# A change to a kernel

A Trainium2 kernel in Tile. Each change is traced through the code before it is run; then its result is given, and at the end why.

## The inputs

From the reference program:

~~~python
D_MODEL = 1024
BATCH = 1
SEQ = 512
DEPTH = 1
M_HEADS = 4
M_V_WIDTH = 2 * D_MODEL
M_QK_WIDTH = D_MODEL
M_DV = M_V_WIDTH // M_HEADS
M_DK = M_QK_WIDTH // M_HEADS
M_CHUNK = 128
CONV_K = 4
A_HEADS = D_MODEL // 128
A_DH = 64
A_QK_WIDTH = A_HEADS * 2 * A_DH
A_V_WIDTH = A_HEADS * 2 * A_DH
Q_BLOCK = 128
REL_BUCKETS = 32
REL_MAX_DIST = 128
EPS = 1e-6
SPLITS = (M_QK_WIDTH, M_QK_WIDTH, M_V_WIDTH, M_V_WIDTH, M_V_WIDTH, M_HEADS, M_HEADS,
          A_QK_WIDTH, A_QK_WIDTH, A_V_WIDTH, A_V_WIDTH, D_MODEL, D_MODEL)
N_IN = 3 * M_QK_WIDTH - M_QK_WIDTH + 3 * M_V_WIDTH + 2 * M_HEADS + 2 * A_QK_WIDTH + 2 * A_V_WIDTH + 2 * D_MODEL
kernel_name = "hybrid_mlstm_diffattn_gated_block"
_drawn_inputs = setup_inputs
def setup_inputs(seed: int = 0) -> dict:
    key = jax.random.key(seed)
    ks = jax.random.split(key, 24)
    nrm = jax.random.normal
    f32 = jnp.float32
    x = nrm(ks[0], (BATCH, SEQ, D_MODEL), f32)
    c = nrm(ks[1], (BATCH, D_MODEL), f32)
    norm_g = 1.0 + 0.05 * nrm(ks[2], (DEPTH, D_MODEL), f32)
    w_ada = 0.5 * D_MODEL ** -0.5 * nrm(ks[3], (DEPTH, D_MODEL, 3 * D_MODEL), f32)
    b_ada = 0.02 * nrm(ks[4], (DEPTH, 3 * D_MODEL), f32)
    w_in = D_MODEL ** -0.5 * nrm(ks[5], (DEPTH, D_MODEL, N_IN), f32)
    b_i = 0.1 * nrm(ks[6], (DEPTH, M_HEADS), f32)
    b_f = jnp.linspace(3.0, 6.0, M_HEADS, dtype=f32)[None] + 0.1 * nrm(ks[7], (DEPTH, M_HEADS), f32)
    b_if = jnp.concatenate([b_i, b_f], axis=-1)
    conv_w = CONV_K ** -0.5 * nrm(ks[8], (DEPTH, CONV_K, 2 * M_QK_WIDTH), f32)
    conv_b = 0.02 * nrm(ks[9], (DEPTH, 2 * M_QK_WIDTH), f32)
    mnorm_g = 1.0 + 0.05 * nrm(ks[10], (DEPTH, M_V_WIDTH), f32)
    w_proj_m = M_V_WIDTH ** -0.5 * nrm(ks[11], (DEPTH, M_V_WIDTH, D_MODEL), f32)
    lam_q1 = 0.1 * nrm(ks[12], (DEPTH, A_DH), f32)
    lam_k1 = 0.1 * nrm(ks[13], (DEPTH, A_DH), f32)
    lam_q2 = 0.1 * nrm(ks[14], (DEPTH, A_DH), f32)
    lam_k2 = 0.1 * nrm(ks[15], (DEPTH, A_DH), f32)
    anorm_g = 1.0 + 0.05 * nrm(ks[16], (DEPTH, A_V_WIDTH), f32)
    w_proj_a = A_V_WIDTH ** -0.5 * nrm(ks[17], (DEPTH, A_V_WIDTH, D_MODEL), f32)
    w_out = D_MODEL ** -0.5 * nrm(ks[18], (DEPTH, D_MODEL, D_MODEL), f32)
    rel_bias = 0.5 * nrm(ks[19], (REL_BUCKETS, A_HEADS), f32)
    final_g = 1.0 + 0.05 * nrm(ks[20], (D_MODEL,), f32)
    return {"x": x, "c": c, "norm_g": norm_g, "w_ada": w_ada, "b_ada": b_ada, "w_in": w_in,
            "b_if": b_if, "conv_w": conv_w, "conv_b": conv_b, "mnorm_g": mnorm_g, "w_proj_m": w_proj_m,
            "lam_q1": lam_q1, "lam_k1": lam_k1, "lam_q2": lam_q2, "lam_k2": lam_k2, "anorm_g": anorm_g,
            "w_proj_a": w_proj_a, "w_out": w_out, "rel_bias": rel_bias, "final_g": final_g}
def setup_inputs(seed=0):
    import zlib
    import numpy as np
    out = dict(_drawn_inputs(seed))
    spreads = {}
    factors = {'norm_g': 5.159,
     'b_ada': 4.244,
     'conv_b': 186.133,
     'mnorm_g': 8.0,
     'lam_q1': 8.0,
     'lam_k1': 5.171,
     'lam_q2': 64.0,
     'lam_k2': 8.0,
     'anorm_g': 8.0,
     'rel_bias': 3.319}
    for name, (base, spread) in spreads.items():
        noise = np.random.default_rng([zlib.crc32(name.encode()), seed]).standard_normal(out[name].shape)
        drawn = base * np.exp(spread * noise) if base else spread * noise
        out[name] = __import__('jax').numpy.asarray(drawn.astype(out[name].dtype))
    for name, factor in factors.items():
        out[name] = (out[name] * factor).astype(out[name].dtype)
    return out
~~~

## The kernel

This version passes the check below.

~~~python
import math
from contextlib import ExitStack
import concourse.bass as bass
import concourse.tile as tile
from concourse import mybir
from concourse._compat import with_exitstack
from concourse.masks import make_identity
F32 = mybir.dt.float32
F32R = mybir.dt.float32r
AF = mybir.ActivationFunctionType
ALU = mybir.AluOpType
S = 512
D = 1024
P = 128
NK = D // P
NT = S // P
MH = 4
AH = 8
EPS = 1e-6
LAM_INIT = 0.8 - 0.6 * math.exp(-0.3 * 0)
BIG = 3.0e38
RL = 640
PB = 2
TB = 5
C_QM, C_KM, C_VM, C_OM, C_ZM = 0, 1024, 2048, 4096, 6144
C_IF = 8192
C_QA, C_KA, C_VA, C_ZA, C_GM, C_GA = 8200, 9224, 10248, 11272, 12296, 13320
SM_NG, SM_BA, SM_CW, SM_CB, SM_MG, SM_AG = 0, 8, 32, 96, 112, 128
SM_N = 136
def _granules():
    g = [("F", k) for k in range(NK)]
    for p in range(1, 4):
        g += [("B", C_QA + 256 * p), ("B", C_KA + 256 * p)]
        g += [("A", C_VA + 256 * p, 0), ("A", C_VA + 256 * p, 1)]
        g += [("B", C_QA + 256 * p + 128), ("B", C_KA + 256 * p + 128)]
        g += [("B", C_ZA + 256 * p), ("B", C_ZA + 256 * p + 128)]
    for c in range(8):
        g.append(("B", C_GA + 128 * c))
    for h in range(MH):
        for c in (C_QM, C_KM):
            g += [("B", c + 256 * h), ("B", c + 256 * h + 128)]
        for v in range(2):
            g += [("A", C_VM + 512 * h + 256 * v, 0), ("A", C_VM + 512 * h + 256 * v, 1)]
        g += [("B", C_ZM + 512 * h + 128 * i) for i in range(4)]
        g += [("B", C_OM + 512 * h + 128 * i) for i in range(4)]
    for c in range(8):
        g.append(("B", C_GM + 128 * c))
    return g
GRANULES = _granules()
GIDX = {g: i for i, g in enumerate(GRANULES)}
@with_exitstack
def hybrid_block_kernel(ctx: ExitStack, tc: tile.TileContext, xT, x, c, wada2, wada, win, wif, wpm, wpa, wout,
                        small, lamv, bif, relb, onehot, fing, out):
    nc = tc.nc
    PSUM = bass.MemoryType.PSUM
    const = ctx.enter_context(tc.tile_pool(name="const", bufs=1))
    stg = ctx.enter_context(tc.tile_pool(name="stg", bufs=3))
    sb = ctx.enter_context(tc.tile_pool(name="sb", bufs=1))
    acc = ctx.enter_context(tc.tile_pool(name="acc", bufs=4, space=PSUM))
    core = ctx.enter_context(tc.tile_pool(name="core", bufs=4, space=PSUM))
    dram = ctx.enter_context(tc.tile_pool(name="dram", bufs=1, space=bass.MemoryType.DRAM))
    _n = [0]
    def nm(s):
        _n[0] += 1
        return f"{s}_{_n[0]}"
    def tmp(w=512, dt=F32):
        return sb.tile([P, w], dt, tag="tmp", bufs=TB, name=nm("tmp"))
    def acc_ps():
        return acc.tile([P, 512], F32, tag="acc", name=nm("acc"))
    def core_ps():
        return core.tile([P, 512], F32, tag="core", name=nm("core"))
    def out_ps():
        return core.tile([P, 512], F32, tag="core", name=nm("core"))
    recent = {}
    def copy_r(eng, dst, src, scale=None):
        if eng == "act":
            if scale is None:
                recent["act"] = nc.scalar.copy(dst, src)
            else:
                nc.scalar.activation(dst, src, AF.Copy, scale=scale)
        elif eng == "pool":
            nc.gpsimd.tensor_scalar(dst, src, 1.0 if scale is None else scale, 0.0, ALU.mult, ALU.add)
        else:
            if scale is None:
                nc.vector.tensor_copy(dst, src)
            else:
                nc.vector.tensor_scalar(dst, src, scale, None, ALU.mult)
    def pin(inst, eng):
        tc.add_manual_dep(inst.ins, recent[eng].ins.name,
                          mybir.DependencyInfo(mybir.DependencyClass.NoSync, mybir.DependencyReason.DATA),
                          reason="issue order")
    def split(hi, lo, src, eng="act", scale=None):
        copy_r(eng, hi, src, scale)
        if scale is None:
            recent["dve"] = nc.vector.tensor_tensor(lo, src, hi.bitcast(F32), ALU.subtract)
        else:
            nc.vector.scalar_tensor_tensor(lo, src, scale, hi.bitcast(F32), ALU.mult, ALU.subtract)
    last = [None]
    last_mm = [None]
    def inorder(inst):
        if last[0] is not None:
            tc.add_manual_dep(inst.ins, last[0].ins.name,
                              mybir.DependencyInfo(mybir.DependencyClass.NoSync, mybir.DependencyReason.DATA),
                              reason="issue order")
        last[0] = inst
    def mm3(ps, lhs, rhs, start, stop, head=False, swap=False):
        l, r = ((1, 0), (0, 1)) if swap else ((0, 1), (1, 0))
        a = nc.tensor.matmul(ps, lhs[0], rhs[0], start=start, stop=False)
        b = nc.tensor.matmul(ps, lhs[l[0]], rhs[l[1]], start=False, stop=False)
        c = nc.tensor.matmul(ps, lhs[r[0]], rhs[r[1]], start=False, stop=stop)
        last_mm[0] = c
        if head:
            inorder(a)
            inorder(b)
            inorder(c)
    def load_granule(src):
        raw = stg.tile([P, D], F32, tag="raw", name=nm("raw"))
        nc.sync.dma_start(raw, src)
        return raw
    def split_granule(src):
        raw = load_granule(src)
        hi = stg.tile([P, D], F32R, tag="whi", name=nm("whi"))
        lo = stg.tile([P, D], F32R, tag="wlo", name=nm("wlo"))
        with tc.high_priority():
            split(hi, lo, raw, eng="act")
        return hi, lo
    gens = []
    def tick():
        for g in list(gens):
            if next(g, StopIteration) is StopIteration:
                gens.remove(g)
    def drain():
        while gens:
            tick()
    crow = stg.tile([1, D], F32, tag="raw", name="crow")
    nc.sync.dma_start(crow, c)
    xt = []
    for k in range(NK):
        t = sb.tile([P, S], F32, tag="hp", bufs=16, name=nm("xt"))
        nc.sync.dma_start(t, xT[k])
        xt.append(t)
    sm = const.tile([P, SM_N], F32, name="sm")
    nc.sync.dma_start(sm, small)
    lam4 = sb.tile([P, 384], F32, tag="bt", bufs=3, name="lam4")
    bift = const.tile([MH, 2], F32, name="bift")
    oneh = sb.tile([32, RL], F32, tag="bt", bufs=3, name="oneh")
    relt = const.tile([32, AH], F32, name="relt")
    ident = const.tile([P, P], F32, name="ident")
    make_identity(nc, ident)
    onesf = const.tile([P, P], F32, name="onesf")
    nc.vector.memset(onesf, 1.0)
    ones_w = sb.tile([P, S], F32R, tag="qk", bufs=10, name="ones_w")
    nc.vector.memset(ones_w.bitcast(F32), 1.0)
    ones_r = const.tile([P, P], F32R, name="ones_r")
    nc.vector.tensor_copy(ones_r, onesf)
    epsc = const.tile([P, 1], F32, name="epsc")
    nc.vector.memset(epsc, EPS)
    def rstd(ms_ps, scale, r=None, in_turn=None):
        r = tmp() if r is None else r
        nc.scalar.activation(r, ms_ps, AF.Abs_reciprocal_sqrt, bias=epsc, scale=scale)
        u = tmp()
        act = nc.scalar.activation(u, r, AF.Square)
        a = nc.vector.scalar_tensor_tensor(u, ms_ps, EPS / scale, u, ALU.add, ALU.mult)
        if in_turn is not None:
            recent["act"] = act
            in_turn(a)
        b = nc.vector.scalar_tensor_tensor(r, u, -3.0 / scale, r, ALU.add, ALU.mult)
        if in_turn is not None:
            in_turn(b)
        return r
    def issue_after(inst, earlier):
        tc.add_manual_dep(inst.ins, earlier.ins.name,
                          mybir.DependencyInfo(mybir.DependencyClass.NoSync, mybir.DependencyReason.DATA),
                          reason="issue order")
    def toe(hd):
        nc.sync.dma_start(toe_d[hd], rev_d[hd:hd + 1].to_broadcast([P, RL]))
    def bias_tile(hd):
        if hd + 2 < AH:
            toe(hd + 2)
        bt = sb.tile([P, S], F32, tag="bt", bufs=3, name=nm("bt"))
        flat = toe_d[hd].rearrange("p l -> (p l)")
        v = flat[P - 1:P - 1 + P * (RL - 1)].rearrange("(p l) -> p l", l=RL - 1)[:, 0:S]
        nc.sync.dma_start(bt, v)
        a = nc.gpsimd.affine_select(bt[:, 384:512], bt[:, 384:512], [[-1, P]], ALU.is_ge, BIG, base=0,
                                    channel_multiplier=1)
        issue_after(a, x_done[0])
        return bt
    csl = sb.tile([P, D], F32, tag="v", bufs=2, name="csl")
    csl_done = []
    idle = core_ps()
    def keep_warm(n, after=None):
        for _ in range(n):
            a = nc.tensor.matmul(idle, ones_r, ones_w, start=True, stop=True)
            if after is not None:
                issue_after(a, after)
    crow2 = stg.tile([1, D], F32, tag="raw", name="crow2")
    th_done = nc.scalar.activation(crow2, crow, AF.Tanh, scale=0.5)
    nc.vector.scalar_tensor_tensor(crow, crow2, 1.0, crow, ALU.add, ALU.mult)
    for i in range(2):
        ps = core_ps()
        a = nc.tensor.matmul(ps, onesf[0:1, :], crow[:, i * S:(i + 1) * S], start=True, stop=True)
        csl_done.append(nc.scalar.activation(csl[:, i * S:(i + 1) * S], ps, AF.Copy, scale=0.5))
    keep_warm(2, a)
    mod = const.tile([P, 24], F32, name="mod")
    csl2 = []
    def gate_col(j):
        raw = stg.tile([P, D], F32, tag="raw", name=nm("raw"))
        nc.sync.dma_start(raw, wada[j])
        for i in range(2):
            ws, m = raw[:, i * S:(i + 1) * S], mod[:, 16 + j:17 + j]
            nc.vector.tensor_tensor_reduce(ws, ws, csl2[i], 1.0, 0.0 if i == 0 else m, ALU.mult, ALU.add, m)
    warm = const.tile([P, 1], F32, name="warm")
    before = nc.scalar.activation(warm, epsc, AF.Abs_reciprocal_sqrt)
    issue_after(before, th_done)
    xsum = [sb.tile([P, S], F32, tag="z", bufs=8, name=nm("xsum")) for _ in range(2)]
    for k in range(NK):
        i, start = (0, k == 0) if k < 5 else (1, k == 5)
        sq = xsum[i] if start else tmp()
        a = nc.scalar.activation(sq, xt[k], AF.Square, scale=1.0 / 32)
        issue_after(a, before)
        if k == 5:
            for b in csl_done:
                issue_after(b, a)
        if not start:
            x_sum = nc.vector.tensor_add(xsum[i], xsum[i], sq)
    x_done = [None, None]
    mod_last = [x_sum]
    def in_turn(a):
        issue_after(a, mod_last[0])
        mod_last[0] = a
    wa = [None] * NK
    def mod_load(k):
        if k % 3 < 2:
            wa[k] = sb.tile([P, 2, D], F32, tag="p", bufs=PB, name=nm("wa"))
        else:
            wa[k] = sb.tile([P, 2, D], F32, tag="sw", name=nm("wa"))
        nc.sync.dma_start(wa[k], wada2[k])
    def mod_parts(k):
        for j in range(2):
            in_turn(nc.vector.tensor_tensor_reduce(wa[k][:, j, :], wa[k][:, j, :], csl, 1.0, 0.0, ALU.mult, ALU.add,
                                                   mod[:, 8 * j + k:8 * j + k + 1]))
        m, b = (t[:, 0:16].rearrange("p (a b) -> p b a", b=8)[:, k, :] for t in (mod, mod_b))
        in_turn(nc.vector.tensor_add(m, m, b))
    ngh = const.tile([P, NK], F32, name="ngh")
    in_turn(nc.vector.tensor_scalar(ngh, sm[:, SM_NG:SM_NG + NK], -0.5, None, ALU.mult))
    mod_b = const.tile([P, 24], F32, name="mod_b")
    in_turn(nc.vector.tensor_copy(mod_b, sm[:, SM_BA:SM_BA + 24]))
    in_turn(nc.vector.tensor_scalar(mod_b[:, 8:16], mod_b[:, 8:16], 1.0, None, ALU.add))
    ps = core_ps()
    for i in range(2):
        nc.tensor.matmul(ps, onesf, xsum[i], start=(i == 0), stop=(i == 1))
    rx = sb.tile([P, S], F32, tag="z", bufs=8, name="rx")
    mod_load(0)
    mod_parts(0)
    first_raw = load_granule(win[GIDX[("F", 0)]])
    rstd(ps, 1.0, rx, in_turn)
    def x_gain(k):
        return nc.scalar.activation(xt[k], xt[k], AF.Copy, scale=ngh[:, k:k + 1])
    x_gain(0)
    x_gain(1)
    nc.sync.dma_start(oneh, onehot)
    nc.sync.dma_start(relt, relb)
    toe_d = dram.tile([AH, P, RL], F32, name="toe_d")
    rev = sb.tile([AH, RL], F32, tag="bt", bufs=3, name="rev")
    rev_copy = []
    for (a, b) in ((0, 512), (512, RL)):
        ps = core_ps()
        m = nc.tensor.matmul(ps[0:AH, 0:b - a], relt, oneh[:, a:b], start=True, stop=True)
        rev_copy.append(nc.scalar.activation(rev[:, a:b], ps[0:AH, 0:b - a], AF.Copy, scale=-1.0))
    keep_warm(12, m)
    rev_d = dram.tile([AH, RL], F32, name="rev_d")
    nc.scalar.dma_start(rev_d, rev)
    h_hi = const.tile([P, NK, S], F32R, name="h_hi")
    h_lo = const.tile([P, NK, S], F32R, name="h_lo")
    def proj_b(col):
        hi, lo = split_granule(win[GIDX[("B", col)]])
        ps = acc_ps()
        for k in range(NK):
            ksl = slice(k * P, (k + 1) * P)
            mm3(ps, (hi[:, ksl], lo[:, ksl]), (h_hi[:, k, :], h_lo[:, k, :]), k == 0, k == NK - 1)
        recent["pe"] = last_mm[0]
        return ps
    def mm_v(pss, k, w):
        for t in range(NT):
            o = pss[t // 2][:, (t % 2) * 256:(t % 2) * 256 + 256]
            tsl = slice(t * P, (t + 1) * P)
            mm3(o, (h_hi[:, k, tsl], h_lo[:, k, tsl]), w, t % 2 == 0 and k == 0, t % 2 == 1 and k == NK - 1)
    def evac_v(pss):
        v = sb.tile([P, 2, NT, 256], F32R, tag="v", bufs=2, name=nm("v"))
        vh, vl = v[:, 0], v[:, 1]
        for i in range(2):
            split(vh[:, 2 * i:2 * i + 2, :].rearrange("p a b -> p (a b)"),
                  vl[:, 2 * i:2 * i + 2, :].rearrange("p a b -> p (a b)"), pss[i])
        return vh, vl
    def proj_v(col, half, pss):
        hi, lo = split_granule(win[GIDX[("A", col, half)]])
        for kk in range(4):
            wsl = slice(kk * 256, kk * 256 + 256)
            mm_v(pss, half * 4 + kk, (hi[:, wsl], lo[:, wsl]))
        v = evac_v(pss) if half else None
        tick()
        return v
    def qk_tile():
        return sb.tile([P, S], F32R, tag="qk", bufs=10, name=nm("qk"))
    def silu2(ps):
        t = tmp()
        nc.scalar.activation(t, ps, AF.Tanh, scale=0.5)
        z = sb.tile([P, S], F32, tag="z", bufs=8, name=nm("z"))
        nc.vector.scalar_tensor_tensor(z, t, 1.0, ps, ALU.add, ALU.mult)
        return z
    KOFF = {0: 0, 1: 512, 3: 896, 2: 1152}
    QOFF = [0, 128, 384, 768]
    LO, HI = slice(0, 64), slice(64, 128)
    def evac_qa(ps):
        q = []
        for m, (a, b) in enumerate(((LO, HI), (HI, LO))):
            t = qk_tile()
            nc.scalar.activation(t[a], ps[a], AF.Copy, scale=-0.125)
            nc.vector.scalar_tensor_tensor(t[b], ps[a], -0.125, t[a].bitcast(F32), ALU.mult, ALU.subtract)
            q.append(t)
        return q
    def evac_ka(ps):
        kh, kl = [], qk_tile()
        for a, b in ((LO, HI), (HI, LO)):
            t = qk_tile()
            nc.scalar.copy(t[a], ps[a])
            nc.scalar.copy(t[b], ps[a])
            nc.vector.tensor_tensor(kl[a], ps[a], t[a].bitcast(F32), ALU.subtract)
            kh.append(t)
        return kh, kl
    ha = [None] * AH
    za = [None] * AH
    va = [None] * AH
    def hp_tiles():
        return (sb.tile([P, S], F32R, tag="hp", bufs=16, name=nm("hh")),
                sb.tile([P, S], F32R, tag="hp", bufs=16, name=nm("hl")))
    live = {"p": 0, "sw": 0}
    def attn_head(hd, q, k):
        while live["p"] == PB:
            yield
        live["p"] += 1
        bt = bias_tile(hd)
        vs = slice((hd % 2) * P, (hd % 2) * P + P)
        pt = sb.tile([P, 2, 1280], F32, tag="p", bufs=PB, name=nm("pt"))
        mn = sb.tile([P, NT, 2], F32, tag="mn", bufs=3, name=nm("mn"))
        ls = sb.tile([P, NT, 2], F32, tag="ls", bufs=3, name=nm("ls"))
        kh, kl = k
        yield
        for qb in range(NT):
            w = P * (qb + 1)
            wn = max(w, 256)
            qs = slice(qb * P, qb * P + P)
            for m, a in enumerate((LO, HI)):
                ps = core_ps()[:, 0:wn]
                inorder(nc.tensor.matmul(ps, q[m][:, qs], kh[m][:, 0:wn], start=True, stop=False))
                inorder(nc.tensor.matmul(ps, q[m][a, qs], kl[a, 0:wn], start=False, stop=True))
                pp = pt[:, m, QOFF[qb]:QOFF[qb] + w]
                nc.vector.tensor_tensor_reduce(pp, ps[:, 0:w], bt[:, S - w:S], 1.0, BIG, ALU.add, ALU.min,
                                               mn[:, qb, m:m + 1])
                nc.scalar.activation(pp, pp, AF.Exp, scale=-1.0, bias=mn[:, qb, m:m + 1],
                                     accum_out=ls[:, qb, m:m + 1])
            if qb > 0:
                yield
        nc.vector.reciprocal(ls, ls)
        nc.vector.tensor_scalar(ls[:, :, 1], ls[:, :, 1], nlam, None, ALU.mult)
        for qb in range(NT):
            w = P * (qb + 1)
            p1 = pt[:, 0, QOFF[qb]:QOFF[qb] + w]
            p2 = pt[:, 1, QOFF[qb]:QOFF[qb] + w]
            nc.scalar.activation(p2, p2, AF.Copy, scale=ls[:, qb, 1:2])
            nc.vector.scalar_tensor_tensor(p1, p1, ls[:, qb, 0:1], p2, ALU.mult, ALU.add)
        yield
        while live["sw"]:
            yield
        live["sw"] = 1
        sw = sb.tile([P, 2, 1408], F32R, tag="sw", name=nm("sw"))
        ah, al = sw[:, 0, :], sw[:, 1, :]
        nc.gpsimd.memset(sw[:, :, 896:1024].bitcast(F32), 0.0)
        for kbs, o0 in (((0,), KOFF[0]), ((1,), KOFF[1]), ((3, 2), KOFF[3] + P)):
            ps = core_ps()
            n = 0
            for kb in kbs:
                for qb in range(kb, NT):
                    o = QOFF[qb] + kb * P
                    inorder(nc.tensor.transpose(ps[:, n:n + P], pt[:, 0, o:o + P], ident))
                    n += P
            split(ah[:, o0:o0 + n], al[:, o0:o0 + n], ps[:, 0:n])
        live["p"] -= 1
        yield
        ps = out_ps()
        for kb in range(NT):
            c0 = min(kb, 2) * P
            a = slice(KOFF[kb], KOFF[kb] + S - c0)
            mm3(ps[:, c0:S], (va[hd][0][:, kb, vs], va[hd][1][:, kb, vs]), (ah[:, a], al[:, a]),
                kb == 0, kb == NT - 1, head=True)
        live["sw"] = 0
        o_t = sb.tile([P, S], F32, tag="z", bufs=8, name=nm("o"))
        nc.scalar.copy(o_t, ps)
        sq = tmp()
        nc.scalar.activation(sq, ps, AF.Square)
        sh, sl = tmp(dt=F32R), tmp(dt=F32R)
        split(sh, sl, sq, eng="dve")
        yield
        ps = out_ps()
        inorder(nc.tensor.matmul(ps, ones_r, sh, start=True, stop=False))
        inorder(nc.tensor.matmul(ps, ones_r, sl, start=False, stop=True))
        r = rstd(ps, 1.0 / 128)
        nc.vector.tensor_mul(o_t, o_t, r)
        while za[hd] is None:
            yield
        z = za[hd]
        nc.vector.scalar_tensor_tensor(z, o_t, agc[:, hd:hd + 1], z, ALU.mult, ALU.mult)
        ha[hd] = hp_tiles()
        split(ha[hd][0], ha[hd][1], z, eng="dve")
    acol = const.tile([P, NT * MH], F32, name="acol")
    me_d = dram.tile([MH, 2 * S], F32, name="me_d")
    def if_gates():
        wraw = stg.tile([P, D], F32, tag="raw", name="wraw_if")
        nc.gpsimd.memset(wraw, 0.0)
        wr3 = wraw.rearrange("p (k n) -> p k n", n=P)
        for o in (0, 64):
            nc.sync.dma_start(wr3[:, :, o:o + MH], wif[:, :, MH:2 * MH])
            nc.sync.dma_start(wr3[:, :, o + 32:o + 32 + MH], wif[:, :, 0:MH])
        wih = stg.tile([P, D], F32R, tag="whi", name="wih")
        nc.scalar.copy(wih, wraw)
        wm = wih.rearrange("p (k n) -> p k n", n=P)
        nc.vector.tensor_tensor(wm[:, :, 64:128], wr3[:, :, 64:128], wm[:, :, 64:128].bitcast(F32), ALU.subtract)
        ps = acc_ps()
        for k in range(NK):
            for i, hx in enumerate((h_hi, h_lo)):
                nc.tensor.matmul(ps, wih[:, k * P:(k + 1) * P], hx[:, k, :], start=(k == 0 and i == 0),
                                 stop=(k == NK - 1 and i == 1))
        g_i = sb.tile([P, S], F32, tag="z", bufs=8, name="g_i")[0:MH, :]
        g_p = sb.tile([P, S], F32, tag="z", bufs=8, name="g_p")[0:MH, :]
        for g, o, col in ((g_p, 0, 1), (g_i, 32, 0)):
            nc.scalar.activation(g, ps[o:o + MH, :], AF.Identity, bias=bift[:, col:col + 1])
            nc.vector.tensor_tensor(g, ps[o + 64:o + 64 + MH, :], g, ALU.add)
        yield
        for _ in range(2):
            yield
        ps = core_ps()
        for t in range(NT):
            pin(nc.tensor.transpose(ps[:, t * MH:(t + 1) * MH], g_p[:, t * P:(t + 1) * P], ident[0:MH, 0:MH]), "pe")
        work = sb.tile([P, S], F32, tag="me", bufs=2, name="work")
        f, e, r, q = (work[:, 16 * i:16 * i + 16] for i in range(4))
        nc.vector.tensor_copy(f, ps[:, 0:NT * MH])
        yield
        nc.scalar.activation(e, f, AF.Abs)
        nc.scalar.activation(e, e, AF.Exp, scale=-1.0)
        yield
        nc.vector.tensor_scalar(r, e, 2.0, None, ALU.add)
        nc.vector.reciprocal(r, r)
        nc.vector.tensor_mul(e, e, r)
        nc.vector.tensor_mul(r, e, e)
        nc.vector.tensor_scalar(q, r, 1.0 / 17, None, ALU.mult)
        yield
        for n in (15, 13, 11, 9, 7, 5, 3):
            nc.vector.scalar_tensor_tensor(q, q, 1.0 / n, r, ALU.add, ALU.mult)
            if n == 9:
                yield
        nc.vector.scalar_tensor_tensor(q, q, 1.0, e, ALU.add, ALU.mult)
        nc.vector.tensor_scalar(f, f, 0.0, None, ALU.min)
        nc.vector.scalar_tensor_tensor(f, q, -2.0, f, ALU.mult, ALU.add)
        yield
        ps = core_ps()
        for t in range(NT):
            pin(nc.tensor.transpose(ps[0:MH, t * P:(t + 1) * P], f[:, t * MH:(t + 1) * MH], ident), "pe")
        nc.scalar.copy(g_p, ps[0:MH, :])
        yield
        g_F = sb.tile([P, S], F32, tag="me", bufs=2, name="g_F")[0:MH, :]
        ones = tmp()[0:MH, :]
        nc.gpsimd.memset(ones, 1.0)
        pin(nc.vector.tensor_tensor_scan(g_F, ones, g_p, 0.0, ALU.mult, ALU.add), "dve")
        nc.vector.tensor_sub(g_i, g_i, g_F)
        yield
        nc.vector.tensor_tensor_scan(g_p, g_i, g_i, 0.0, ALU.max, ALU.max)
        nc.sync.dma_start(me_d[:, 0:S], g_p)
        nc.vector.tensor_add(g_F, g_F, g_p)
        nc.scalar.activation(g_F, g_F, AF.Exp, scale=-1.0)
        nc.sync.dma_start(me_d[:, S:2 * S], g_F)
        yield
        ps = core_ps()
        for j in range(NT):
            pin(nc.tensor.transpose(ps[:, j * MH:(j + 1) * MH], g_i[:, j * P:(j + 1) * P], ident[0:MH, 0:MH]), "pe")
        nc.vector.tensor_copy(acol, ps[:, 0:NT * MH])
    fq = [acc_ps() for _ in range(2)]
    fk = [acc_ps() for _ in range(2)]
    fv = [core_ps() for _ in range(2)]
    fz = [out_ps() for _ in range(2)]
    for k in range(NK):
        raw = load_granule(win[GIDX[("F", k)]]) if k > 0 else first_raw
        if k < NK - 1:
            mod_load(k + 1)
        hi = stg.tile([P, D], F32R, tag="whi", name=nm("whi"))
        lo = stg.tile([P, D], F32R, tag="wlo", name=nm("wlo"))
        a = nc.scalar.copy(hi, raw)
        issue_after(a, recent["act"])
        recent["act"] = a
        t, b = xt[k], mod[:, k:k + 1]
        x_done[0] = nc.vector.scalar_tensor_tensor(t, t, mod[:, 8 + k:9 + k], rx, ALU.mult, ALU.mult)
        in_turn(x_done[0])
        x_done[1] = recent["act"] = nc.scalar.activation(h_hi[:, k, :], t, AF.Identity, bias=b)
        in_turn(nc.vector.tensor_tensor(lo, raw, hi.bitcast(F32), ALU.subtract))
        h_dve = nc.vector.scalar_tensor_tensor(h_lo[:, k, :], t, b, h_hi[:, k, :].bitcast(F32), ALU.add,
                                               ALU.subtract)
        in_turn(h_dve)
        if k < NK - 1:
            mod_parts(k + 1)
        if k == 0:
            for a in rev_copy:
                issue_after(a, x_done[1])
        if k < NK - 2:
            issue_after(x_gain(k + 2), x_done[1])
        else:
            csl2.append(sb.tile([P, S], F32, tag="hp", bufs=16, name=nm("csl")))
            i = k - NK + 2
            nc.scalar.copy(csl2[i], csl[:, i * S:(i + 1) * S])
        for i in range(2):
            for n, f in enumerate((fq, fk)):
                ws = slice(n * 256 + i * P, n * 256 + i * P + P)
                mm3(f[i], (hi[:, ws], lo[:, ws]), (h_hi[:, k, :], h_lo[:, k, :]), k == 0, k == NK - 1,
                    swap=True)
        mm_v(fv, k, (hi[:, 512:768], lo[:, 512:768]))
        for i in range(2):
            ws = slice(768 + i * P, 768 + i * P + P)
            mm3(fz[i], (hi[:, ws], lo[:, ws]), (h_hi[:, k, :], h_lo[:, k, :]), k == 0, k == NK - 1)
        if k == 1:
            nc.sync.dma_start(lam4[:, 0:256], lamv)
            nc.sync.dma_start(bift, bif)
        if k in (5, 6):
            toe(k - 5)
        if k == 4:
            lamt = lam4[:, 256:384]
            in_turn(nc.vector.tensor_mul(lamt, lam4[:, 0:128], lam4[:, 128:256]))
            lam2 = const.tile([P, 2], F32, name="lam2")
            nc.vector.tensor_reduce(lam2, lamt.rearrange("p (a b) -> p a b", b=64), mybir.AxisListType.X, ALU.add)
            nc.scalar.activation(lam2, lam2, AF.Exp)
            nlam = const.tile([P, 1], F32, name="nlam")
            nc.vector.tensor_sub(nlam, lam2[:, 1:2], lam2[:, 0:1])
            nc.vector.tensor_scalar(nlam, nlam, -LAM_INIT, None, ALU.add)
            agc = const.tile([P, 8], F32, name="agc")
            a = nc.vector.tensor_scalar(agc, sm[:, SM_AG:SM_AG + 8], -0.5 / 256 * (1.0 - LAM_INIT), None, ALU.mult)
            mgc = const.tile([P, 16], F32, name="mgc")
            issue_after(a, h_dve)
            a = nc.vector.tensor_scalar(mgc, sm[:, SM_MG:SM_MG + 16], -0.25 / 4096, None, ALU.mult)
            issue_after(a, h_dve)
    q0, k0 = evac_qa(fq[0]), evac_ka(fk[0])
    q1, k1 = evac_qa(fq[1]), evac_ka(fk[1])
    va[0] = va[1] = evac_v(fv)
    for i in range(2):
        za[i] = silu2(fz[i])
    gens.append(if_gates())
    tick()
    gens.append(attn_head(0, q0, k0))
    tick()
    gens.append(attn_head(1, q1, k1))
    gt_d = dram.tile([16, P, S], F32, name="gt_d")
    waiting = [("a", b) for b in range(8)] + [("m", b) for b in range(4)]
    def merge_gate(br, b):
        t = tmp()
        nc.scalar.activation(t, proj_b((C_GA if br == "a" else C_GM) + 128 * b), AF.Tanh, scale=0.5)
        return t
    def early_gate():
        br, b = waiting.pop(0)
        if 4 > len(waiting) - 4 >= 0:
            gate_col(2 * (len(waiting) - 4))
            gate_col(2 * (len(waiting) - 4) + 1)
        nc.sync.dma_start(gt_d[b + (8 if br == "m" else 0)], merge_gate(br, b))
        tick()
    for p in range(1, 4):
        for i in range(2):
            hd = 2 * p + i
            q = evac_qa(proj_b(C_QA + 128 * hd))
            tick()
            k = evac_ka(proj_b(C_KA + 128 * hd))
            gens.append(attn_head(hd, q, k))
            tick()
            if i == 0:
                early_gate()
                pss = [acc_ps(), acc_ps()]
                proj_v(C_VA + 256 * p, 0, pss)
                va[hd] = va[hd + 1] = proj_v(C_VA + 256 * p, 1, pss)
            early_gate()
        for i in range(2):
            za[2 * p + i] = silu2(proj_b(C_ZA + 256 * p + 128 * i))
            tick()
    while waiting:
        early_gate()
    gate_d = dram.tile([8, P], F32, name="gate_d")
    ps = core_ps()
    nc.vector.tensor_add(mod[:, 16:24], mod[:, 16:24], mod_b[:, 16:24])
    nc.tensor.transpose(ps[0:8, 0:P], mod[:, 16:24], ident)
    gt_row = tmp()[0:8, 0:P]
    nc.scalar.activation(gt_row, ps[0:8, 0:P], AF.Copy, scale=0.5)
    nc.sync.dma_start(gate_d, gt_row)
    ya_d = dram.tile([8, P, S], F32, name="ya_d")
    def attn_proj(b):
        t = sb.tile([P, S], F32, tag="z", bufs=8, name=nm("ga"))
        nc.sync.dma_start(t, gt_d[b])
        hi, lo = split_granule(wpa[b])
        ps = acc_ps()
        for k in range(AH):
            ksl = slice(k * P, (k + 1) * P)
            mm3(ps, (hi[:, ksl], lo[:, ksl]), ha[k], k == 0, k == AH - 1)
        nc.vector.scalar_tensor_tensor(t, t, 1.0, ps, ALU.add, ALU.mult)
        nc.sync.dma_start(ya_d[b], t)
        tick()
    JOFF = [0, 512, 896, 1152]
    JT = [0, 128, 256, 256]
    def conv_silu(ps, cbk):
        y, xc = tmp(), tmp()
        nc.scalar.copy(xc, ps)
        w = lambda j: sm[:, SM_CW + cbk * 4 + j:SM_CW + cbk * 4 + j + 1]
        nc.scalar.activation(y, ps, AF.Identity, scale=w(3), bias=sm[:, SM_CB + cbk:SM_CB + cbk + 1])
        for j in range(3):
            sft = 3 - j
            nc.vector.scalar_tensor_tensor(y[:, sft:S], xc[:, 0:S - sft], w(j), y[:, sft:S], ALU.mult, ALU.add)
        t = tmp()
        nc.scalar.activation(t, y, AF.Tanh, scale=0.5)
        nc.vector.scalar_tensor_tensor(y, t, 1.0, y, ALU.add, ALU.mult)
        return y
    def mlstm_qk(h, c0, i, scale):
        y = conv_silu(proj_b(c0 + 256 * h + 128 * i), (c0 // 128) + 2 * h + i)
        t = (qk_tile(), qk_tile())
        split(t[0], t[1], y, scale=scale)
        tick()
        return t
    ym = [None] * 8
    def proj_m(h, hm, g, done=None):
        hi, lo = split_granule(wpm[h * 4 + g])
        pss = [acc_ps(), acc_ps()]
        for kk in range(4):
            for i in range(2):
                wsl = slice(kk * 256 + i * P, kk * 256 + i * P + P)
                mm3(pss[i], (hi[:, wsl], lo[:, wsl]), hm[kk], kk == 0, kk == 3)
        for i, ps in enumerate(pss):
            b = g * 2 + i
            if done is not None:
                done(b, ps)
            elif h == 0:
                ym[b] = sb.tile([P, S], F32, tag="hp", bufs=16, name=nm("ym"))
                nc.scalar.copy(ym[b], ps)
            else:
                nc.vector.tensor_add(ym[b], ps, ym[b])
        tick()
    def mlstm_core(h, q, k, v, hv):
        mt = sb.tile([P, S], F32, tag="me", bufs=2, name=nm("mt"))
        et = sb.tile([P, S], F32, tag="me", bufs=2, name=nm("et"))
        nc.sync.dma_start(mt, me_d[h:h + 1, 0:S].to_broadcast([P, S]))
        nc.sync.dma_start(et, me_d[h:h + 1, S:2 * S].to_broadcast([P, S]))
        wt = sb.tile([P, 1408], F32, tag="p", bufs=PB, name=nm("wt"))
        for j in range(NT):
            w = S - JT[j]
            ws = wt[:, JOFF[j]:JOFF[j] + w]
            nc.gpsimd.affine_select(ws, mt[:, JT[j]:S], [[1, w]], ALU.is_ge, BIG, base=JT[j] - P * j,
                                    channel_multiplier=-1)
            nc.scalar.activation(ws, ws, AF.Exp, scale=-1.0, bias=acol[:, j * MH + h:j * MH + h + 1])
        yield
        sw = sb.tile([P, 2, 1408], F32R, tag="sw", name=nm("sw"))
        sh, sl = sw[:, 0, :], sw[:, 1, :]
        for j in range(NT):
            w = S - JT[j]
            js = slice(JOFF[j], JOFF[j] + w)
            ps = core_ps()
            jb = slice(j * P, j * P + P)
            for kk in range(2):
                mm3(ps[:, 0:w], (k[kk][0][:, jb], k[kk][1][:, jb]), (q[kk][0][:, JT[j]:S], q[kk][1][:, JT[j]:S]),
                    kk == 0, kk == 1, head=True)
            nc.vector.tensor_mul(wt[:, js], ps[:, 0:w], wt[:, js])
            split(sh[:, js], sl[:, js], wt[:, js], eng="act")
            if j > 0:
                nc.gpsimd.tensor_add(wt[:, JT[j]:S], wt[:, JT[j]:S], wt[:, js])
            yield
        dh, dl = tmp(dt=F32R), tmp(dt=F32R)
        split(dh, dl, wt[:, 0:S], eng="dve")
        yield
        ps = out_ps()
        inorder(nc.tensor.matmul(ps, ones_r, dh, start=True, stop=False))
        inorder(nc.tensor.matmul(ps, ones_r, dl, start=False, stop=True))
        rd = sb.tile([P, S], F32, tag="me", bufs=2, name=nm("rd"))
        nc.scalar.activation(rd, ps, AF.Abs)
        nc.vector.tensor_max(rd, rd, et)
        nc.vector.reciprocal(rd, rd)
        while len(v) < 2:
            yield
        for d in range(4):
            ps = out_ps()
            vd = slice((d % 2) * P, (d % 2) * P + P)
            for j in range(NT):
                js = slice(JOFF[j], JOFF[j] + S - JT[j])
                mm3(ps[:, JT[j]:S], (v[d // 2][0][:, j, vd], v[d // 2][1][:, j, vd]), (sh[:, js], sl[:, js]),
                    j == 0, j == NT - 1, head=True)
            t = sb.tile([P, S], F32, tag="z", bufs=8, name=nm("h"))
            nc.vector.tensor_mul(t, ps, rd)
            hv.append(t)
            yield
    def mlstm_tail(h, hv, zv, ssum, hm):
        rh, rl = tmp(dt=F32R), tmp(dt=F32R)
        with tc.high_priority():
            split(rh, rl, ssum, eng="dve")
        for _ in range(1 if h == MH - 1 else 2):
            yield
        ps = out_ps()
        inorder(nc.tensor.matmul(ps, ones_r, rh, start=True, stop=False))
        inorder(nc.tensor.matmul(ps, ones_r, rl, start=False, stop=True))
        rs = rstd(ps, 1.0 / 2048)
        yield
        for d in range(4):
            (nc.vector if h == MH - 1 and d % 2 == 0 else nc.gpsimd).tensor_mul(hv[d], hv[d], rs)
            z = zv[d]
            nc.vector.scalar_tensor_tensor(z, hv[d], mgc[:, h * 4 + d:h * 4 + d + 1], z, ALU.mult, ALU.mult)
            t = hp_tiles()
            split(t[0], t[1], z, eng="act")
            hm.append(t)
            if d == 1:
                yield
    def premerge(b, g):
        ya = tmp()
        nc.sync.dma_start(ya, ya_d[b])
        nc.vector.scalar_tensor_tensor(ym[b], g, 1.0, ym[b], ALU.add, ALU.mult)
        nc.gpsimd.tensor_add(ym[b], ya, ym[b])
    def load_gate(b, g):
        nc.sync.dma_start(g, gt_d[8 + b])
        return g
    wo = [None] * NK
    def out_weights(k):
        raw = stg.tile([P, D], F32, tag="raw", name=nm("raw"))
        nc.sync.dma_start(raw, wout[k])
        if k < 3:
            t = [x_[:, 2 * k:2 * k + 2, :].rearrange("p a b -> p (a b)") for x_ in (h_hi, h_lo)]
        elif k < 7:
            tag, bufs = {3: ("v", 2), 4: ("p", PB), 5: ("p", PB), 6: ("sw", 1)}[k]
            w2 = sb.tile([P, 2, D], F32R, tag=tag, bufs=bufs, name=nm("wo"))
            t = [w2[:, 0, :], w2[:, 1, :]]
        else:
            t = [stg.tile([P, D], F32R, tag=n_, name=nm(n_)) for n_ in ("whi", "wlo")]
        split(t[0], t[1], raw, eng="act")
        wo[k] = t
    gt = [None] * 8
    pend = None
    for h in range(MH):
        q, k, v, hv = [], [], [], []
        for i in range(2):
            for c0, scale, lst in ((C_QM, 1.0 / 64, q), (C_KM, None, k)):
                if lst is q:
                    pss = [acc_ps(), acc_ps()]
                lst.append(mlstm_qk(h, c0, i, scale))
                if pend is not None and i == 1:
                    proj_m(*pend, 0 if lst is q else 2)
                r = proj_v(C_VM + 512 * h + 256 * i, 0 if lst is q else 1, pss)
                if r is not None:
                    v.append(r)
                if pend is not None and i == 1:
                    proj_m(*pend, 1 if lst is q else 3)
        if h == 0:
            while None in ha:
                tick()
            for b in range(8):
                attn_proj(b)
        gens.append(mlstm_core(h, q, k, v, hv))
        tick()
        zv = []
        for d in range(4):
            zv.append(silu2(proj_b(C_ZM + 512 * h + 128 * d)))
            tick()
            if h == MH - 1:
                premerge(d, load_gate(d, tmp()))
                if d == 3:
                    out_weights(4)
        ssum = tmp()
        for d in range(4):
            ps = proj_b(C_OM + 512 * h + 128 * d)
            while len(hv) <= d:
                tick()
            t = tmp()
            nc.scalar.activation(t, ps, AF.Tanh, scale=0.5)
            nc.vector.scalar_tensor_tensor(hv[d], t, 1.0, hv[d], ALU.add, ALU.mult)
            if d == 0:
                nc.scalar.activation(ssum, hv[d], AF.Square)
            else:
                t = tmp()
                nc.scalar.activation(t, hv[d], AF.Square)
                (nc.vector if d == 3 else nc.gpsimd).tensor_add(ssum, ssum, t)
            tick()
        hm = []
        gens.append(mlstm_tail(h, hv, zv, ssum, hm))
        next(gens[-1])
        pend = (h, hm)
    gf = sb.tile([P, 2, D], F32, tag="v", bufs=2, name="gf")
    gate_b, fg = gf[:, 0, :], gf[:, 1, :]
    nc.sync.dma_start(gate_b, gate_d.rearrange("a b -> (a b)").unsqueeze(0).to_broadcast([P, D]))
    nc.sync.dma_start(fg, fing.to_broadcast([P, D]))
    for b in range(4, 8):
        ps = proj_b(C_GM + 128 * b)
        tick()
        gt[b] = sb.tile([P, S], F32, tag="z", bufs=8, name=nm("gm"))
        nc.scalar.activation(gt[b], ps, AF.Tanh, scale=0.5)
    drain()
    for k in (3, 5, 6):
        out_weights(k)
    for b in range(4):
        premerge(4 + b, gt[4 + b])
        gt[b] = load_gate(b, sb.tile([P, S], F32, tag="z", bufs=8, name=nm("gm")))
    yt = []
    def merge(b, ps):
        nc.vector.scalar_tensor_tensor(gt[b], gt[b], 1.0, ps, ALU.add, ALU.mult)
        (nc.vector if b >= 6 else nc.gpsimd).tensor_add(gt[b], gt[b], ym[b])
        t = (sb.tile([P, S], F32R, tag="qk", bufs=10, name=nm("yh")),
             sb.tile([P, S], F32R, tag="hp", bufs=16, name=nm("yl")))
        split(t[0], t[1], gt[b], eng="act")
        yt.append(t)
    for g in range(4):
        proj_m(*pend, g, done=merge)
    for k in (0, 1, 2, 7):
        out_weights(k)
    def rows(t):
        return slice(t * P, (t + 1) * P)
    def out_mm(ps, t, ns, ks):
        for k in ks:
            mm3(ps, (yt[k][0][:, rows(t)], yt[k][1][:, rows(t)]), (wo[k][0][:, ns], wo[k][1][:, ns]),
                k == 0, k == NK - 1)
    def residual(ps, xr, o, ns, ss):
        nc.vector.tensor_mul(o, ps, gate_b[:, ns])
        nc.vector.tensor_add(xr[:, ns], xr[:, ns], o)
        nc.scalar.activation(o, xr[:, ns], AF.Square, scale=1.0 / 32, accum_out=ss)
        nc.vector.tensor_mul(xr[:, ns], xr[:, ns], fg[:, ns])
    LATE = 5
    halves = (slice(0, 512), slice(512, D))
    first = [acc_ps(), core_ps()]
    for n in range(2):
        out_mm(first[n], 0, halves[n], range(LATE))
    for t in range(NT):
        xr = stg.tile([P, D], F32, tag="raw", name=nm("xr"))
        nc.sync.dma_start(xr, x[rows(t), :])
        ss = sb.tile([P, 5], F32, tag="ss", bufs=2, name=nm("ss"))
        parts = halves if t < NT - 1 else (slice(0, 512), slice(512, 768), slice(768, D))
        os = [sb.tile([P, S], F32, tag="z", bufs=8, name=nm("o")) for _ in range(2)]
        for n, ns in enumerate(parts):
            ps = first[n] if t == 0 else acc_ps() if n % 2 == 0 else core_ps()
            ps = ps[:, 0:ns.stop - ns.start]
            out_mm(ps, t, ns, range(LATE if t == 0 else 0, NK))
            o = os[ns.start // 512][:, ns.start % 512:ns.start % 512 + ns.stop - ns.start]
            residual(ps, xr, o, ns, ss[:, n:n + 1])
            if n < len(parts) - 1:
                nc.vector.tensor_add(ss[:, 3:4], ss[:, n:n + 1], epsc if n == 0 else ss[:, 3:4])
        n = len(parts) - 1
        nc.scalar.activation(ss[:, 4:5], ss[:, n:n + 1], AF.Sqrt, bias=ss[:, 3:4])
        nc.vector.reciprocal(ss[:, 4:5], ss[:, 4:5])
        for n, ns in enumerate(halves):
            if n == 0:
                nc.scalar.activation(os[n], xr[:, ns], AF.Copy, scale=ss[:, 4:5])
                nc.scalar.dma_start(out[rows(t), ns], os[n])
            else:
                nc.vector.tensor_scalar(os[n], xr[:, ns], ss[:, 4:5], None, ALU.mult)
                nc.sync.dma_start(out[rows(t), ns], os[n])
def _onehot(np):
    rel = 511 - np.arange(RL)
    n = np.maximum(rel, 0)
    large = 16 + (np.log(np.maximum(n, 1).astype(np.float32) / np.float32(16)) / np.float32(math.log(8.0))
                  * np.float32(16)).astype(np.int32)
    b = np.where(n < 16, n, np.minimum(large, 31))
    return (np.arange(32)[:, None] == b[None, :]).astype(np.float32)
def kernel(**inputs):
    import numpy as np
    import concourse.bacc as _bacc
    from concourse.bass_utils import run_bass_kernel_spmd as _run
    a = {k: np.asarray(v) for k, v in inputs.items()}
    x = np.ascontiguousarray(a["x"][0])
    w_in = a["w_in"][0]
    wb = w_in.reshape(NK, P, -1)
    win = np.empty((len(GRANULES), P, D), np.float32)
    for i, g in enumerate(GRANULES):
        if g[0] == "F":
            for j, c0 in enumerate((C_QA, C_KA, C_VA, C_ZA)):
                win[i, :, j * 256:j * 256 + 256] = wb[g[1], :, c0:c0 + 256]
        elif g[0] == "B":
            win[i] = wb[:, :, g[1]:g[1] + P].transpose(1, 0, 2).reshape(P, D)
        else:
            win[i] = wb[4 * g[2]:4 * g[2] + 4, :, g[1]:g[1] + 256].transpose(1, 0, 2).reshape(P, D)
    wada = a["w_ada"][0].T.reshape(24, P, D)
    cols = lambda v, n: v.reshape(n, P).T
    small = np.empty((P, SM_N), np.float32)
    small[:, SM_NG:SM_NG + 8] = cols(a["norm_g"][0], 8)
    small[:, SM_BA:SM_BA + 24] = cols(a["b_ada"][0], 24)
    small[:, SM_CW:SM_CW + 64] = a["conv_w"][0].reshape(4, 16, P).transpose(2, 1, 0).reshape(P, 64)
    small[:, SM_CB:SM_CB + 16] = cols(a["conv_b"][0], 16)
    small[:, SM_MG:SM_MG + 16] = cols(a["mnorm_g"][0], 16)
    small[:, SM_AG:SM_AG + 8] = cols(a["anorm_g"][0], 8)
    lamv = np.concatenate([a["lam_q1"][0], a["lam_q2"][0], a["lam_k1"][0], a["lam_k2"][0]])
    ins = {
        "xT": x.T.reshape(NK, P, S),
        "x": x,
        "c": a["c"],
        "wada2": wada[0:16].reshape(2, 8, P, D).transpose(1, 2, 0, 3),
        "wada": wada[16:24],
        "win": win,
        "wif": wb[:, :, C_IF:C_IF + 8].transpose(1, 0, 2),
        "wpm": a["w_proj_m"][0].reshape(4, 4, P, 4, 256).transpose(0, 3, 2, 1, 4).reshape(16, P, D),
        "wpa": a["w_proj_a"][0].reshape(8, P, 8, P).transpose(2, 1, 0, 3).reshape(8, P, D),
        "wout": a["w_out"][0].reshape(NK, P, D),
        "small": small,
        "lamv": np.broadcast_to(lamv[None, :], (P, 256)),
        "bif": a["b_if"][0].reshape(2, MH).T,
        "relb": a["rel_bias"],
        "onehot": _onehot(np),
        "fing": a["final_g"].reshape(1, D),
    }
    nc = _bacc.Bacc("TRN2", target_bir_lowering=False, num_devices=1)
    arrays, args = {}, []
    for name, v in ins.items():
        v = np.ascontiguousarray(v)
        arrays[f"in_{name}_dram"] = v
        args.append(nc.dram_tensor(f"in_{name}_dram", v.shape, mybir.dt.from_np(v.dtype), kind="ExternalInput").ap())
    args.append(nc.dram_tensor("out_0_dram", (S, D), F32, kind="ExternalOutput").ap())
    with tile.TileContext(nc) as tc:
        hybrid_block_kernel(tc, *args)
    r = _run(nc, [arrays], core_ids=[0])
    return r.results[0]["out_0_dram"].reshape(1, S, D)
~~~

## The check

Each version is built for the chip and then run in the instruction-level simulator with its race detector on. The run must end, and the outputs must be finite and agree with the reference within bounds. A version can fail by a data race, a semaphore race, a deadlock, NaN or inf, wrong values, a read of memory that it has not written, or a refusal by the build. The simulator fills memory that was never written with NaN and refuses most reads of bytes that still belong to an earlier tile. Tile gives a tile its slot at its first write; tiles of one tag take their slots in the order in which the code first writes them, while other ready work may be reordered; a deadlock over slots is found when the kernel is built.

## Change 1, to the kernel above

~~~diff
--- before.py
+++ after.py
@@ -56,8 +56,8 @@
     const = ctx.enter_context(tc.tile_pool(name="const", bufs=1))
     stg = ctx.enter_context(tc.tile_pool(name="stg", bufs=3))
     sb = ctx.enter_context(tc.tile_pool(name="sb", bufs=1))
-    acc = ctx.enter_context(tc.tile_pool(name="acc", bufs=4, space=PSUM))
-    core = ctx.enter_context(tc.tile_pool(name="core", bufs=4, space=PSUM))
+    acc = ctx.enter_context(tc.tile_pool(name="acc", bufs=3, space=PSUM))
+    core = ctx.enter_context(tc.tile_pool(name="core", bufs=5, space=PSUM))
     dram = ctx.enter_context(tc.tile_pool(name="dram", bufs=1, space=bass.MemoryType.DRAM))
     _n = [0]
     def nm(s):
~~~

### Trace

1. The diff has one hunk with two lines.
 - `acc`: `bufs=4` becomes `bufs=3`. Tag "acc", each tile `[P, 512]` F32, which is 2 KiB per partition or one bank.
 - `core`: `bufs=4` becomes `bufs=5`. Tag "core", same tile size; both `core_ps` and `out_ps` use it.
 - No shape, index, semaphore or instruction changes.

2. Space. Before: 4 + 4 = 8 banks. After: 3 + 5 = 8 banks of 2 KiB, or 16 KiB per partition. The Trainium skill's PSUM page gives 8 banks per partition, so the pools fit exactly and the build has no ground to refuse on space.

3. Core demand in the first projection. `idle`, the two `csl` tiles, the rms `ps` and the two `rev` tiles come first. Each has its last access before or near the F loop, and none waits for an F-loop result that itself needs a core slot. `fv` and `fz` then take 2 + 2 = 4. Five slots hold these, with one spare, so the larger pool creates no shortage.

4. Acc demand in the same place. The lines are `fq = [acc_ps() for _ in range(2)]` and `fk = [acc_ps() for _ in range(2)]`, four tiles. Slots go out at first write. At k = 0 the loop `for i in range(2): for n, f in enumerate((fq, fk))` writes in the order fq[0], fk[0], fq[1], fk[1]. The first three take slots 0, 1 and 2. The fourth, the `mm3(f[i], ...)` with i = 1, n = 1, finds none free.

5. When does one of the three slots come free? Each accumulates with `k == 0, k == NK - 1`, so its last matmul is at k = 7. It is read only after that, by `evac_qa(fq[0])`, `evac_ka(fk[0])` or `evac_qa(fq[1])`. A release waits for all accessors, so the earliest one follows the k = 7 matmuls and the evacuation of that tile.

6. Question: can the scheduler simply postpone fk[1]'s matmuls and run the other three tiles through k = 7 first? These `mm3` calls pass no `head=True`, so `inorder` adds no edge among them, and the postponement is not excluded by issue-order edges. The operands have to be checked instead.

7. The operands come from `hi = stg.tile([P, D], F32R, tag="whi", ...)` and `lo` with tag "wlo", in `stg` with `bufs=3`.
 - k = 0: hi0 and lo0 take slot 0 of their tags.
 - k = 1 and k = 2: slots 1 and 2.
 - k = 3: hi3, first written by `a = nc.scalar.copy(hi, raw)`, needs hi0's slot.
 The readers of hi0 include fk[1]'s k = 0 matmul, with `ws` = 256 + 128 to 512. Postponing that matmul therefore keeps hi0 alive.

8. The cycle, followed round:
 - fk[1] at k = 0 waits for an acc slot.
 - That slot waits for the k = 7 matmul of fq[0], fk[0] or fq[1].
 - The k = 7 matmul reads hi7, whose tag order puts it behind hi3.
 - hi3 waits for the release of hi0.
 - hi0 waits for fk[1] at k = 0.
 No link depends on priorities or timing. Work at k = 0, 1 and 2 for the other tiles can finish, after which the loop stops. Tag "wlo" gives the same cycle through lo0.

9. Could a different tile release an acc slot? No acc tile is written before `fq`: the preamble uses `core_ps()` only. `if_gates` takes `acc_ps()` after the loop and stands behind fk[1] in first-write order. The two pools are separate, so the spare fifth core bank cannot serve tag "acc".

10. Remaining acc users, briefly. `proj_b` holds one. `proj_v` holds two across halves, and with one `proj_b` between them the total is 3, which fits. With `pend` set and i = 1, `proj_m(*pend, 1)` wants two more while `pss` is open, a total of 4. There all weights are one granule and the `hm` tiles already exist, so the first of its tiles can finish its four kk steps and be evacuated, letting the second start. That place costs order rather than a cycle. It is not reached anyway.

11. Hazards of data. Every tile in a bank is still ordered by Tile's releases, and `start=True` opens the accumulation in each bank. No new address, operand or alias appears, so neither a race nor wrong values is introduced ahead of the stall.

12. Weighing. The one fault found is the wait cycle between the fourth open accumulator and the three-deep weight staging, in the F loop. It holds on every schedule and would be met while slots are being assigned, before any simulation. The forecast is a deadlock found at build time.

Verdict before the run: it deadlocks (chance of passing: 2 in 100).

### Result

The version deadlocked.

~~~text
DeadlockException: Deadlock detected!
Tile acc_29_201 (needed by I-228, InstMatmult from kernel.py::108) is waiting for a slot of tag 'acc' of pool 'acc' (bufs=3); all of that tag's slots are held by acc_26_198, acc_27_199, acc_28_200.
Tile whi_47_345 (needed by I-347, InstTensorCopy from kernel.py::496) is waiting for a slot of tag 'whi' of pool 'stg' (bufs=3); all of that tag's slots are held by whi_35_208, whi_39_253, whi_43_300.
Tile sw_134_1004 (needed by I-1005, InstMemset from kernel.py::378) is waiting for a slot of tag 'sw' of pool 'sb' (bufs=1); all of that tag's slots are held by wa_50_388.
Tile raw_57_488 (needed by I-489, InstDMACopy from kernel.py::118) is waiting for a slot of tag 'raw' of pool 'stg' (bufs=3); all of that tag's slots are held by raw_45_341, raw_49_386, raw_53_442.
Tile wa_58_490 (needed by I-491, InstDMACopy from kernel.py::237) is waiting for a slot of tag 'p' of pool 'sb' (bufs=2); all of that tag's slots are held by wa_46_343, wa_54_444.
Tile bt_138_1036 (needed by I-1037, InstDMACopy from kernel.py::183) is waiting for a slot of tag 'bt' of pool 'sb' (bufs=3); all of that tag's slots are held by bt_82_652, bt_96_719, lam4_92.
If the tiles on a line above must be live at the same time, raise bufs= for their tag or give some of them another tag.
  line 915, in kernel: with tile.TileContext(nc) as tc:
~~~

## Trying a fix

Step 8 found this fault: acc_29_201 is its fourth accumulator, fk[1], shut out by acc_26_198, acc_27_199 and acc_28_200 (bufs=3), and whi_47_345 is its hi3. The F loop must open only three "acc" tiles; step 3's spare core bank can hold fk[1].

~~~diff
--- before.py
+++ after.py
@@ -485,5 +485,5 @@
         nc.vector.tensor_copy(acol, ps[:, 0:NT * MH])
     fq = [acc_ps() for _ in range(2)]
-    fk = [acc_ps() for _ in range(2)]
+    fk = [acc_ps(), core_ps()]
     fv = [core_ps() for _ in range(2)]
     fz = [out_ps() for _ in range(2)]
~~~

The F loop now opens three acc tiles and five core tiles, exactly the two pools. Its core tiles need every preamble bank freed, as the four did before, and none of those releases waits for an F result. The remaining risk is proj_m while pss is open: four acc tiles wanted, but its first tile can finish and be evacuated before the second starts. A pass is likely. Chance of passing: 90 in 100.

The patched version passed the check.

The pass confirms that moving `fk[1]` to `core` breaks the wait cycle and that `proj_m` beside an open `pss` builds with three "acc" slots. The patch cures the fault and keeps both pool sizes, but gives up the spare "core" bank in the F loop. Moving `fq[1]` or `fk[0]` instead would give the same counts; that was not run. The patched version was not run on a chip. The try's words that none of the preamble's releases "waits for an F result" go too far: at k = 0 the loop places both `rev_copy` activations behind `x_done[1]`, which the F loop makes. That activation waits for no matmul of the F loop, so no cycle follows, as step 3 has it.

## Why change 1 failed

The rule comes from the message and the code: a tag needs as many slots as tiles that must be live at once. A tile whose work can be postponed does not count as one of these, but postponing it holds its operands, so the staging pool sets how far that can go.

Before the change, `acc` had one slot for each tile of `fq` and `fk`, so none of these four had to wait for another's slot and the three-deep staging of `hi` and `lo` could turn over.

On a chip. The build stops while the instructions are being ordered, so no program exists and nothing reaches a chip.

The trace in hindsight. The forecast was right. Steps 4, 7 and 8 decided it. The message confirms the two slot waits of the cycle; the links between them come from the code. Step 6's doubt, whether the fourth accumulator could be postponed to the end, is settled by the "whi" line, which shows three weight tiles still held. Steps 7 and 8 follow hi0 alone; hi1 and hi2 are held in the same way by the matmuls of `fk[1]` at k = 1 and k = 2, so hi3 cannot take their slots either. The lo0 cycle of step 8 is not named by the message, though the code supports it. Step 9 is right that the fifth core bank cannot serve tag "acc", yet a tile can be given the other tag, which is what the patched version does. Step 10's later places, not reached in the failing version, are built and run with three "acc" slots in the patched version, and its pass agrees with that step: no cycle arises there.

To carry over. When a PSUM pool loses a buffer, count the accumulators that a loop keeps open from its first to its last trip, then check whether the staged operands have enough slots to let one of them be postponed. An equal total of eight banks across two pools does not help the tag that lost one, unless a tile moves to the tag that gained one.
